# A change to a kernel

A Trainium2 kernel in Tile for eight cores. Each change is traced through the code before it is run; then its result is given, and at the end why.

## The inputs

From the reference program:

~~~python
D_MODEL = 2048
BATCH = 1
SEQ = 256
DEPTH = 2
A_HEADS = 16
A_KV_HEADS = 2
A_HEAD_DIM = 64
WINDOW = 128
B_HEADS = 8
B_HEAD_DIM = 128
CONV_K = 4
DN_CHUNK = 64
C_WIDTH = D_MODEL
C_GROUPS = 8
C_CHUNK = 128
C_GROUP_DIM = C_WIDTH // C_GROUPS
D_FF = -(-8 * D_MODEL // (3 * 256)) * 256
EPS = 1e-6
A_Q = A_HEADS * A_HEAD_DIM
A_KV = A_KV_HEADS * A_HEAD_DIM
B_W = B_HEADS * B_HEAD_DIM
EVEN_IN = A_Q + 2 * A_KV + 4 * B_W + 2 * B_HEADS
MIX_OUT = A_Q + B_W
EVEN_SPLITS = [int(s) for s in np.cumsum([A_Q, A_KV, A_KV, 3 * B_W, B_W, B_HEADS])]
kernel_name = "hybrid_swa_sink_gdn_gmlp_block"
_drawn_inputs = setup_float32
def setup_float32(seed: int = 0) -> dict:
    key = jax.random.key(0)
    ks = jax.random.split(key, 22)
    ne, no = (DEPTH + 1) // 2, DEPTH // 2
    f32 = jnp.float32
    def nrm(k, shape, scale):
        return jax.random.normal(k, shape, f32) * scale
    def gain(k, shape):
        return 1.0 + 0.05 * jax.random.normal(k, shape, f32)
    return {
        "x": nrm(ks[0], (BATCH, SEQ, D_MODEL), 1.0),
        "even_norm": gain(ks[1], (ne, D_MODEL)),
        "even_w_in": nrm(ks[2], (ne, D_MODEL, EVEN_IN), D_MODEL ** -0.5),
        "even_conv": nrm(ks[3], (ne, CONV_K, 3 * B_W), CONV_K ** -0.5),
        "even_a_log": jnp.log(jax.random.uniform(ks[4], (ne, B_HEADS), f32, 1.0, 16.0)),
        "even_dt_bias": nrm(ks[5], (ne, B_HEADS), 0.1),
        "even_sinks": nrm(ks[6], (ne, A_HEADS), 1.0),
        "even_onorm": gain(ks[7], (ne, B_HEAD_DIM)),
        "even_w_out": nrm(ks[8], (ne, MIX_OUT, D_MODEL), MIX_OUT ** -0.5),
        "odd_norm": gain(ks[9], (no, D_MODEL)),
        "odd_w_in": nrm(ks[10], (no, D_MODEL, 2 * C_WIDTH), D_MODEL ** -0.5),
        "odd_ln_g": gain(ks[11], (no, C_WIDTH)),
        "odd_ln_b": nrm(ks[12], (no, C_WIDTH), 0.02),
        "odd_w_s": nrm(ks[13], (no, C_GROUPS, C_CHUNK, C_CHUNK), C_CHUNK ** -0.5),
        "odd_b_s": 1.0 + nrm(ks[14], (no, C_GROUPS, C_CHUNK), 0.1),
        "odd_w_out": nrm(ks[15], (no, C_WIDTH, D_MODEL), C_WIDTH ** -0.5),
        "ffn_norm": gain(ks[16], (DEPTH, D_MODEL)),
        "ffn_w_gate": nrm(ks[17], (DEPTH, D_MODEL, D_FF), D_MODEL ** -0.5),
        "ffn_w_up": nrm(ks[18], (DEPTH, D_MODEL, D_FF), D_MODEL ** -0.5),
        "ffn_w_down": nrm(ks[19], (DEPTH, D_FF, D_MODEL), D_FF ** -0.5),
        "final_norm": gain(ks[20], (D_MODEL,)),
    }
def setup_float32(seed=0):
    import zlib
    import numpy as np
    out = dict(_drawn_inputs(seed))
    spreads = {}
    factors = {'even_dt_bias': 6.187, 'even_sinks': 3.116, 'odd_ln_g': 3.496, 'odd_ln_b': 8.0}
    for name, (base, spread) in spreads.items():
        noise = np.random.default_rng([zlib.crc32(name.encode()), seed]).standard_normal(out[name].shape)
        drawn = base * np.exp(spread * noise) if base else spread * noise
        out[name] = __import__('jax').numpy.asarray(drawn.astype(out[name].dtype))
    for name, factor in factors.items():
        out[name] = (out[name] * factor).astype(out[name].dtype)
    return out
def setup_inputs():
    return {k: jnp.asarray(v).astype(jnp.bfloat16) for k, v in setup_float32(0).items()}
~~~

## The kernel

This version passes the check below. Parts that the changes do not touch are left out, as marked.

~~~python
from contextlib import ExitStack
import ml_dtypes
import numpy as np
import concourse.bass as bass
from concourse import mybir
BF = mybir.dt.bfloat16
F32 = mybir.dt.float32
AF = mybir.ActivationFunctionType
OP = mybir.AluOpType
ALL = ("core_a", "core_b", "hbm")
RG = [list(range(8))]
D = 2048
KT = 16
FF = 704
GW = 2 * FF
EPS = 1e-6
# ... lines 17 to 35 left out
def _tables():
    p = np.arange(128)[:, None]
    f = np.arange(128)[None, :]
    ident = (p == f).astype(np.float32)
    u = (p <= f).astype(np.float32)
    m_tincl = np.where(p <= f, 0.0, NEG)
    m_tstr = np.where(p < f, 0.0, NEG)
    m_lstr = np.where(f < p, 0.0, NEG)
    m_cur = np.where(f <= p, 0.0, NEG)
# ... lines 45 to 47 left out
    tabs = [ident, u, m_tincl, m_lstr, m_tstr, m_cur, s16, s32 - s16, s64 - s32, 1.0 - s64]
    return np.concatenate(tabs, 1).astype(ml_dtypes.bfloat16)
def kernel(tc, ins, outs):
# ... lines 51 to 55 left out
    mm = nc.tensor.matmul
    V, S, G, T = nc.vector, nc.scalar, nc.gpsimd, nc.tensor
    AXX = mybir.AxisListType.X
    HS = [slice(0, 128), slice(128, 256)]
    with ExitStack() as es:
        cst = es.enter_context(tc.sbuf_pool(name="cst", bufs=1))
        wp = es.enter_context(tc.sbuf_pool(name="wp", bufs=1))
        keep = es.enter_context(tc.sbuf_pool(name="keep", bufs=1))
        tmp = es.enter_context(tc.sbuf_pool(name="tmp", bufs=2))
        nc.scalar.preload_act_table_set("natural_log_exp_and_others")
        rb_att = keep.tile([128, 8, 256], BF, name="rb_att")
        rb_gdn_t = keep.tile([128, 2, 8, 128], BF, name="rb_gdn")
        rb_gdn = [rb_gdn_t[:, h] for h in range(2)]
        rb_h = [keep.tile([128, 8, 2, 128], BF, name=f"rb_h{h}") for h in range(2)]
        rb_ss = [[keep.tile([8, 128], F32, name=f"rb_ss{s}_{h}") for s in range(3)] for h in range(2)]
        rb_rs = [[keep.tile([128, 8, 128], BF, name=f"rb_rs{h}{i}") for i in range(2)] for h in range(2)]
        rb_st = [keep.tile([128, 8, 2], F32, name=f"rb_st{h}") for h in range(2)]
        rb_m = [
            rb_att[:].rearrange("p r (i f) -> p r i f", i=2),
# ... lines 75 to 84 stand in the diff
            s = next(sem_it)
            inc = cc.remote_dma_broadcast_einops(dst, src, remote_sem=s, repeat=repeat, rearrange=rearrange)
            cc.wait_inc(s, inc, acquire=[dst])
        hist, hold = [], []
        def wdma(depth, out, in_):
            i = nc.sync.dma_start(out=out, in_=in_)
            if hold:
                tc.add_manual_dep(
                    i.ins,
                    hold.pop().ins.name,
# ... lines 95 to 104 left out
            hist.append(i)
        st1 = es.enter_context(ExitStack())
        act = st1.enter_context(tc.sbuf_pool(name="act", bufs=1))
        psA = st1.enter_context(tc.psum_pool(name="psA", bufs=2))
        psS = st1.enter_context(tc.psum_pool(name="psS", bufs=5))
# ... lines 110 to 113 left out
        xn = [wp.tile([128, D], BF, name=f"xn{h}", offset=O2 + 4096 * h) for h in range(2)]
        xT = wp.tile([128, KT, 256], BF, name="xT", offset=O2 + 12288)
        junk = wp.tile([128, D], BF, name="junk", offset=O2 + 8192)
        tab = cst.tile([128, 10, 128], BF, name="tab")
        nc.sync.dma_start(out=xn[0][:], in_=x[0:128, :])
        vecs = cst.tile([48, 128], BF, name="vecs")
        V.memset(vecs[:], 0.0)
        vecs2 = cst.tile([8, 128], BF, name="vecs2")
        ones_b = cst.tile([128, 256], BF, name="ones_b")
        G.memset(ones_b[:], 1.0)
        ident = cst.tile([128, 128], BF, name="ident")
        G.affine_select(out=ident[:], in_=ones_b[:, 0:128], compare_op=OP.is_equal, fill=0.0, base=0, pattern=[[-1, 128]], channel_multiplier=1)
        ones_f = cst.tile([128, 128], F32, name="ones_f")
        V.memset(ones_f[:], 1.0)
        tabf = cst.tile([128, 2, 128], F32, name="tabf")
        G.affine_select(out=tabf[:, 0, :], in_=ones_f[:], compare_op=OP.is_equal, fill=0.0, base=0, pattern=[[-1, 128]], channel_multiplier=1)
        G.affine_select(out=tabf[:, 1, :], in_=ones_f[:], compare_op=OP.is_ge, fill=0.0, base=0, pattern=[[1, 128]], channel_multiplier=-1)
        identf, uf = tabf[:, 0, :], tabf[:, 1, :]
        nc.scalar.dma_start(out=vecs[0:16, :], in_=ins["even_norm"][0].rearrange("(r n) -> r n", n=128))
        gp_small = cst.tile([128, 8], F32, name="gp_small")
# ... lines 134 to 149 left out
        for i, n in ((0, "k"), (1, "v"), (2, "q"), (3, "qa"), (5, "z")):
            grp[n] = wp.tile([128, KT, 128], BF, name=f"w_{n}", offset=4096 * i)
        w_ka = wp.tile([128, KT, 64], BF, name="w_ka", offset=4096 * 4)
        w_vb = wp.tile([128, KT, 64], BF, name="w_vb", offset=4096 * 6)
        w_ab2 = cst.tile([128, KT, 2], BF, name="w_ab2")
        w_ab = wp.tile([128, KT, 16], BF, name="w_ab", offset=4096 * 6 + 2112)
# ... lines 156 to 168 left out
        wdma(3, tab[:], d_tab[:, :].rearrange("p (a b) -> p a b", b=128))
        ld_grp("q", pid * 128 + 1280)
        ld_grp("v", pid * 128 + 3328)
        wdma(3, w_ka[:], win[:, :, bass.ds((pid // 4) * 64 + 1024, 64)])
        ld_grp("qa", pid * 128)
        ld_grp("z", pid * 128 + 4352)
        lnb = cst.tile([2, 256], BF, name="lnb")
        V.memset(lnb[:], 1.0)
        nc.sync.dma_start(lnb[0:1, :], ins["odd_ln_b"][:, :])
        wsn = cst.tile([128, 128], BF, name="wsn")
# ... lines 179 to 184 stand in the diff
        m_tincl, m_lstr, m_tstr, m_cur = (tab[:, i, :] for i in range(2, 6))
        b16, b32, b64, b128 = (tab[:, i, :] for i in range(6, 10))
        w_o0 = wp.tile([128, KT, 256], BF, name="w_o0", offset=O0)
        def gu_tile(off, n):
            return wp.tile([128, 2, GW], BF, name=n, offset=off)
        gu0 = [gu_tile(O1 + 5632 * i, f"gua_{i}") for i in range(8)]
        w_oi = [wp.tile([128, KT, 256], BF, name=f"w_oi{i}", offset=8192 * i) for i in range(2)]
        w_oo = wp.tile([128, KT, 256], BF, name="w_oo", offset=16384)
        def ld_gu(L, gu, depth, sub=range(8)):
            src = [ins[n][L].rearrange("(t k p) c -> t p k c", p=128, k=2) for n in ("ffn_w_gate", "ffn_w_up")]
            for i in sub:
                depth = min(depth, 2 if L == 0 and i > 4 else 3)
                wdma(depth, gu[i][:, :, 0:FF], src[0][i])
                nc.sync.dma_start(out=gu[i][:, :, FF : FF + 64], in_=src[1][i][:, :, 640:FF])
                wdma(depth, gu[i][:, :, FF + 64 : GW], src[1][i][:, :, 0:640])
        def ld_dn(L):
            for i in range(6):
                n = 128 if i < 5 else 64
                for a in range(2):
                    c = slice(1024 * a, 1024 * a + 1024)
                    wdma(4, dn[i][0:n, c], ins["ffn_w_down"][L, 128 * i : 128 * i + n, c])
        def ld_256(t, src, depth, off=None):
            r = src.rearrange("(j p) c -> p j c", p=128)
            for a in range(4):
                s = slice(4 * a, 4 * a + 4)
                wdma(depth, t[:, s, :], r[:, s, :] if off is None else r[:, s, bass.ds(off, 256)])
        ld_256(w_o0, ins["even_w_out"][0], 3)
        ld_gu(0, gu0, 3)
        epsc = cst.tile([128, 1], F32, name="epsc")
        V.memset(epsc[:], EPS)
        nhalf = cst.tile([128, 1], F32, name="nhalf")
        V.memset(nhalf[:], -0.5)
        ones8 = cst.tile([8, 128], F32, name="ones8")
        V.memset(ones8[:], 1.0 / D)
        ms = tc.manual_schedule(engines={mybir.EngineType.PE, mybir.EngineType.DVE, mybir.EngineType.Activation, mybir.EngineType.Pool})
        ms.__enter__()
        def keep_warm(n):
            p = psS.tile([128, 256], F32, name="ps_s")
            for _ in range(n):
                mm(p[:], ones_b[:, 0:128], ones_b[:], start=True, stop=True)
        warm = psA.tile([128, 256], F32, name="ps_a")
        for i in range(11):
            mm(warm[:], ones_b[:, 0:128], ones_b[:], start=True, stop=True)
        pv = psS.tile([128, 16], BF, name="ps_s")
        T.transpose(pv[:], vecs[0:16, :], ident[0:16, 0:16])
        g_even = cst.tile([128, 16], F32, name="g_even")
        V.tensor_copy(g_even[:], pv[:])
        xps = {}
        for n in ("k", "q", "v"):
            xps[n] = act.tile([128, 259], BF, name=f"xp_{n}")
            if n == "k":
                ka = act.tile([128, 2, 256], BF, name="ka")
                for e in range(2):
                    G.memset(ka[64 * e : 64 * e + 64, 1 - e, :], 0.0)
            G.memset(xps[n][:, 0:3], 0.0)
# ... lines 240 to 243 left out
        for h in range(2):
            S.activation(junk[:], xn[h][:], AF.Square, accum_out=ssx[:, h : h + 1])
        def x_group(h, b):
            p = psS.tile([128, 4, 128], BF, name="ps_s")
            for i in range(4):
                j = 4 * b + i
                T.transpose(p[:, i, :], xn[h][:, 128 * j : 128 * j + 128], ident[:])
            if h == 0 or b < 3:
                V.tensor_tensor(xT[:, 4 * b : 4 * b + 4, HS[h]], p[:], g_even[:, 4 * b : 4 * b + 4].unsqueeze(2).to_broadcast([128, 4, 128]), op=OP.mult)
            else:
                for i in range(4):
                    j = 4 * b + i
                    S.activation(xT[:, j, HS[h]], p[:, i, :], AF.Copy, scale=g_even[:, j : j + 1])
        G.tensor_copy(w_ab2[:, :, 0:1], w_ab[:, :, bass.ds(pid_g, 1)])
        G.tensor_copy(w_ab2[:, :, 1:2], w_ab[:, :, bass.ds(pid_g + 8, 1)])
        pin = {"k": psA.tile([128, 256], F32, name="ps_a")}
        def inproj_k(h):
            for k in range(KT):
                if h == 0 and k == 8:
                    keep_warm(5)
                mm(pin["k"][:, HS[h]], grp["k"][:, k, :], xT[:, k, HS[h]], start=(k == 0), stop=(k == KT - 1))
# ... lines 265 to 268 left out
        V.tensor_scalar(rx[:], ssx[:], 1.0 / D, EPS, op0=OP.mult, op1=OP.add)
        S.activation(rx[:], rx[:], AF.Ln)
        S.activation(rx[:], rx[:], AF.Exp, scale=-0.5)
        ea = act.tile([128, 1], F32, name="ea")
        S.activation(ea[:], gp_small[:, 0:1], AF.Exp)
        for h in range(2):
            V.tensor_scalar_mul(rxd[:, h, :], ident[:], rx[:, h : h + 1])
# ... lines 276 to 278 left out
        pab = psS.tile([128, 2, 2], F32, name="ps_s")
        def ab_mm(h):
            for k in range(KT):
                mm(pab[:, h, :], xT[:, k, HS[h]], w_ab2[:, k, :], start=(k == 0), stop=(k == KT - 1))
            V.tensor_scalar(ab[:, 0, h : h + 1], pab[:, h, 1:2], rx[:, h : h + 1], gp_small[:, 1:2], op0=OP.mult, op1=OP.add)
# ... lines 284 to 286 left out
        pr = psS.tile([128, 2, 128], F32, name="ps_s")
        for h in range(2):
            mm(pr[:, h, :], ones_f[:], rxd[:, h, :], start=True, stop=True)
        S.copy(rx_bc[:], pr[:].rearrange("p a b -> p (a b)"))
        pv2 = psS.tile([128, 48], BF, name="ps_s")
        T.transpose(pv2[:], vecs[:, :], ident[0:48, 0:48])
        gv = cst.tile([128, 48], F32, name="gv")
# ... lines 294 to 296 left out
        def mk_diag(g, eng=V):
            for i in range(4 * g, 4 * g + 4):
                eng.tensor_scalar_mul(diag[:, i, :], ident[:], gv[:, 28 + i : 29 + i])
# ... lines 300 to 302 left out
        def inproj(n, parts=(0, 1, 2, 3)):
            if n not in pin:
                pin[n] = psA.tile([128, 256], F32, name="ps_a")
            for a in parts:
                for k in range(4 * a, 4 * a + 4):
                    mm(pin[n][:], grp[n][:, k, :], xT[:, k, :], start=(k == 0), stop=(k == KT - 1))
            return pin[n]
        def sig(o, c, step):
            if step == 0:
                S.activation(o[:], c[:], AF.Exp, scale=-1.0)
            elif step == 1:
                S.activation(o[:], o[:], AF.Ln, bias=1.0)
            else:
                S.activation(o[:], o[:], AF.Exp, scale=-1.0)
        cs, pcs, sgs = {}, {}, {}
        def conv_x(n):
            xp = xps[n]
            V.tensor_tensor(xp[:, 3:259], pin[n][:], rx_bc[:], op=OP.mult)
        def conv_mm(n, gi):
            pc = psS.tile([128, 256], F32, name="ps_s")
# ... lines 323 to 329 left out
        def conv_out(n):
            o = act.tile([128, 256], BF, name=f"cs_{n}")
            V.tensor_tensor(o[:], pcs[n][:], sgs[n][:], op=OP.mult)
            cs[n] = o
        def l2n(n, scale):
            o = cs[n]
            sq = tmp.tile([128, 256], BF, name="l2sq", tag="th", bufs=8)
            V.tensor_tensor(sq[:], o[:], o[:], op=OP.mult)
            p = psS.tile([128, 256], F32, name="ps_s")
# ... lines 339 to 341 left out
            S.activation(r[:], r[:], AF.Exp, scale=-0.5)
            return r
        def l2n_out(n, r, scale):
            on = act.tile([128, 256], BF, name=n + "T")
            V.scalar_tensor_tensor(on[:], cs[n][:], scale, r[:], op0=OP.mult, op1=OP.mult)
# ... lines 347 to 349 left out
        V.scalar_tensor_tensor(le[:], ab[:], -1.0, ab[:], op0=OP.mult, op1=OP.max)
        S.activation(le[:], le[:], AF.Exp, scale=-1.0)
# ... lines 352 to 354 left out
        V.scalar_tensor_tensor(sp[:], a_raw, 0.0, le[:, 0, :], op0=OP.max, op1=OP.add)
        lbeta = act.tile([128, 2], F32, name="lbeta")
        V.scalar_tensor_tensor(lbeta[:], b_raw, 0.0, le[:, 1, :], op0=OP.min, op1=OP.subtract)
        gpos = act.tile([128, 2], F32, name="gpos")
        V.tensor_scalar(gpos[:], sp[:], ea[:, 0:1], -1.0, op0=OP.mult, op1=OP.mult)
        beta = act.tile([128, 2], F32, name="beta")
        S.activation(beta[:], lbeta[:], AF.Exp)
        hT = keep.tile([128, 2, 256], F32, name="hT")
        conv_x("k")
        mk_diag(0, G)
        mk_diag(2, G)
        va = [act.tile([128, 64], BF, name=f"va{h}") for h in range(2)]
        def va_mm(h):
            p = psS.tile([128, 64], F32, name="ps_s")
            for k in range(KT):
                mm(p[:], xT[:, k, HS[h]], w_vb[:, k, :], start=(k == 0), stop=(k == KT - 1))
            return p
        def inproj_ka(parts):
            if "ka" not in pin:
                pin["ka"] = psA.tile([64, 256], F32, name="ps_a")
            for a in parts:
                for k in range(4 * a, 4 * a + 4):
                    mm(pin["ka"][:], w_ka[:, k, :], xT[:, k, :], start=(k == 0), stop=(k == KT - 1))
        pg = psS.tile([128, 2], F32, name="ps_s")
# ... lines 379 to 382 left out
        V.tensor_tensor(gamlb[:], pg[:], lbeta[:], op=OP.add)
        dec, pgl, decD, exs = [], [], [], []
        def pgl_mm(h):
            pp_ = psS.tile([128, 2, 128], F32, name="ps_s")
            mm(pp_[:, 0, :], gpos[:, h : h + 1].to_broadcast([128, 128]), uf, start=True, stop=True)
            mm(pp_[:, 1, :], gpos[:, h : h + 1].to_broadcast([128, 128]), uf, start=True, stop=False)
            mm(pp_[:, 1, :], lbeta[:, h : h + 1].to_broadcast([128, 128]), identf, start=False, stop=True)
            pgl.append(pp_)
        def decay(h):
            ex = act.tile([128, 3, 128], F32, name=f"ex{h}")
            V.scalar_tensor_tensor(ex[:, 0, :], pgl[h][:, 0, :], -1.0, m_lstr, op0=OP.mult, op1=OP.add)
# ... lines 394 to 433 left out
            p = psS.tile([128, 128], F32, name="ps_s")
# ... lines 435 to 455 left out
        pk = psS.tile([128, 128], BF, name="ps_s")
# ... lines 457 to 462 left out
        G.affine_select(out=wsm[:], in_=wsn[:], compare_op=OP.is_ge, fill=0.0, base=0, pattern=[[-1, 128]], channel_multiplier=1)
        dn = [wp.tile([128, D], BF, name=f"dn_{i}", offset=O2 + 4096 * i) for i in range(6)]
# ... lines 465 to 472 left out
            ps = psS.tile([128, 2, 256], F32, name="ps_s")
# ... lines 474 to 499 left out
            pT = psS.tile([128, 2, 2, 128], BF, name="ps_s")
# ... lines 501 to 512 left out
            pav = psS.tile([128, 128], F32, name="ps_s")
# ... lines 514 to 520 left out
                pd[h] = psS.tile([128, 2, 128], F32, name="ps_s")
# ... lines 522 to 532 left out
                px = psS.tile([128, 2, 128], F32, name="ps_s")
# ... lines 534 to 542 left out
                p = psS.tile([128, 128], F32, name="ps_s")
# ... lines 544 to 549 left out
                p = psS.tile([128, 2, 128], F32, name="ps_s")
# ... lines 551 to 590 left out
        pvv = psS.tile([128, 2, 128], BF, name="ps_s")
        for h in range(2):
            T.transpose(pvv[:, h, :], cs["v"][:, HS[h]], ident[:])
        vb = act.tile([128, 2, 128], BF, name="vb")
        for h in range(2):
            S.activation(vb[:, h, :], pvv[:, h, :], AF.Copy, scale=beta[:, h : h + 1])
        merge_b(2)
        for e in range(2):
            V.tensor_tensor(ka[64 * e : 64 * e + 64, e, :], pin["ka"][:], rx_bc[0:64, :], op=OP.mult)
        inproj("qa", (2,))
        phT = psS.tile([128, 2, 2, 128], BF, name="ps_s")
        for h in range(2):
            for i in range(2):
                T.transpose(phT[:, h, i, :], xres_n[h][:, 128 * i : 128 * i + 128], ident[:])
        pws = psS.tile([128, 8], BF, name="ps_s")
        T.transpose(pws[:], vecs2[:, :], ident[0:8, 0:8])
        gv2 = cst.tile([128, 8], F32, name="gv2")
        g_ffn = [gv2[:, 0:2], gv2[:, 4:6]]
        g_odd = gv2[:, 2:4]
        g_ln = gv2[:, 6:8]
        hg0 = keep.tile([128, 2, 256], F32, name="hg0")
        def pre_gain0(h):
            for i in range(2):
                G.tensor_scalar_mul(hg0[:, i, HS[h]], hT[:, i, HS[h]], g_ffn[0][:, i : i + 1])
        XT = [XX[h][:, 1, :] for h in range(2)]
        p = psS.tile([128, 128], F32, name="ps_s")
# ... lines 617 to 622 left out
        pS = psS.tile([128, 128], F32, name="ps_s")
# ... lines 624 to 626 left out
        V.scalar_tensor_tensor(qa[:], pin["qa"][:], 0.125, rx_bc[:], op0=OP.mult, op1=OP.mult)
        inproj("z", (0,))
        for h in range(2):
            S.copy(hT[:, :, HS[h]], phT[:, h])
        S.copy(gv2[:], pws[:])
        for h in range(2):
            pre_gain0(h)
        p = psS.tile([128, 128], F32, name="ps_s")
        mm(p[:], kbg[:], S1[:], start=True, stop=True)
        rB = act.tile([128, 128], BF, name="rB")
        V.tensor_tensor(rB[:], vb[:, 1, :], p[:], op=OP.subtract)
        QK = []
        for h in range(2):
            p = psS.tile([128, 128], F32, name="ps_s")
            mm(p[:], kT[:, HS[h]], qT[:, HS[h]], start=True, stop=True)
            a = act.tile([128, 128], BF, name=f"QK{h}")
            V.tensor_tensor(a[:], p[:], dec[h][:, 2, :], op=OP.mult)
            QK.append(a)
        att_s(0)
        inproj("z", (1,))
        p = psS.tile([128, 128], F32, name="ps_s")
# ... lines 648 to 651 left out
        V.tensor_tensor(qd[:], qT[:, 128:256], eb[:, 0, :], op=OP.mult)
# ... lines 653 to 658 left out
        gsq = tmp.tile([128, 2, 128], BF, name="gsq", tag="th", bufs=8)
        S.activation(gsq[:], pot[:], AF.Square)
# ... lines 661 to 664 left out
        V.tensor_tensor(zs[:], pin["z"][:], rx_bc[:], op=OP.mult)
        V.tensor_single_scalar(zc[:], zs[:], -40.0, op=OP.max)
        att_s(1)
        pn = psS.tile([128, 256], F32, name="ps_s")
        mm(pn[:], ones_b[:, 0:128], gsq[:].rearrange("p a b -> p (a b)"), start=True, stop=True)
        gr = tmp.tile([128, 256], F32, name="gr", tag="t1k", bufs=6)
        S.activation(gr[:], pn[:], AF.Ln, scale=1.0 / 128, bias=epsc[:, 0:1])
# ... lines 672 to 676 left out
        S.activation(gr[:], gr[:], AF.Exp, scale=-0.5)
# ... lines 678 to 680 left out
        send(rb_att[:, :, HS[0]], att[:, HS[0]], repeat="R p f -> S p R f")
        go = act.tile([128, 256], F32, name="go")
        V.scalar_tensor_tensor(go[:], pot[:].rearrange("p a b -> p (a b)"), g_on, zs[:], op0=OP.mult, op1=OP.mult)
        V.tensor_tensor(go[:], go[:], gr[:], op=OP.mult)
# ... lines 685 to 687 left out
        for h in range(2):
            gs = act.tile([128, 128], BF, name=f"gs{h}")
            last = V.tensor_tensor(gs[:], go[:, HS[h]], zo[:, HS[h]], op=OP.mult)
            send(rb_gdn[h], gs[:], repeat="R p f -> S p R f")
        keep_warm(2)
        att_d(1)
        send(rb_att[:, :, HS[1]], att[:, HS[1]], repeat="R p f -> S p R f")
        keep_warm(9)
        def pre_gain(h, gain):
            for i in range(2):
                S.activation(hg0[:, i, HS[h]], hT[:, i, HS[h]], AF.Copy, scale=gain[:, i : i + 1])
        nc.scalar.preload_act_table_set("gelu_and_others")
        ms.__exit__(None, None, None)
        hold.append(last)
        ld_dn(0)
        st1.close()
        psA = es.enter_context(tc.psum_pool(name="psB", bufs=5))
        psS = es.enter_context(tc.psum_pool(name="psT", bufs=3))
        wq = es.enter_context(tc.sbuf_pool(name="wq", bufs=1))
        a_t = [wq.tile([128, 6, 128], BF, name=f"a_{h}") for h in range(2)]
        for h in range(2):
            G.memset(a_t[h][64:128, 5, :], 0.0)
        rs_t = [wq.tile([128, 2, 8, 128], BF, name=f"rs_{h}") for h in range(2)]
        gu1 = [gu_tile(O0, "gub_0")]
        gu1 += [wq.tile([128, 2, GW], BF, name=f"gub_{i}") for i in range(1, 5)]
        gu1 += [gu_tile(O1 + 5632 * i, f"gub_{i}") for i in range(5, 8)]
# ... lines 714 to 716 left out
        ld_gu(1, gu1, 3)
        sqt = {}
        def publish(h, i, gain, src):
            sb = tmp.tile([128, 128], BF, name="hg", tag="tq", bufs=6)
            V.scalar_tensor_tensor(sb[:], src, gain[:, i : i + 1], hg0[:, i, HS[h]], op0=OP.mult, op1=OP.add)
            send(rb_h[h][:, :, i, :], sb[:], repeat="R p f -> S p R f")
            V.tensor_tensor(hT[:, i, HS[h]], hT[:, i, HS[h]], src, op=OP.add)
            if i == 0:
                sqt[h] = tmp.tile([128, 2, 128], BF, name="hsq", tag="th", bufs=8)
            S.activation(sqt[h][:, i, :], hT[:, i, HS[h]], AF.Square)
        def publish_ss(h, stage, next_gain):
            p = psS.tile([128, 128], F32, name="ps_s")
            for i in range(2):
                mm(p[:], ones_b[:, 0:128], sqt[h][:, i, :], start=(i == 0), stop=(i == 1))
            sr = tmp.tile([1, 128], F32, name="hsr", tag="th", bufs=8)
            S.copy(sr[:], p[0:1, :])
            send(rb_ss[h][stage][:], sr[:], repeat="R p f -> S (R p) f")
            if next_gain is not None:
                pre_gain(h, next_gain)
        def rstd_col(h, stage):
            p = psS.tile([128, 1], F32, name="ps_s")
            mm(p[:], rb_ss[h][stage][:], ones8[:, 0:1], start=True, stop=True)
            c = tmp.tile([128, 1], F32, name="rcol")
            V.tensor_single_scalar(c[:], p[:], EPS, op=OP.add)
            G.tensor_tensor(c[:], c[:], nhalf[:], op=OP.pow)
            return c
        def rstd_dg(c):
            dg = tmp.tile([128, 128], F32, name="rdg", tag="th", bufs=8)
            V.tensor_scalar_mul(dg[:], identf, c[:, 0:1])
            return dg
        def rstd_bc(dg):
            p = psS.tile([128, 128], F32, name="ps_s")
            mm(p[:], ones_f[:], dg[:], start=True, stop=True)
            r = tmp.tile([128, 128], F32, name="rbc", tag="th", bufs=8)
            S.copy(r[:], p[:])
            return r
        KO = [2 * r + i for i in range(2) for r in range(8)]
        def w_out(h, ms_=(0, 1)):
            for m in ms_:
                p = psA.tile([128, 128], F32, name="ps_a")
                for k in [*range(8, KT), *range(8)]:
                    rhs = rb_att[:, k, HS[h]] if k < 8 else rb_gdn[h][:, k - 8, :]
                    mm(p[:], w_o0[:, k, 128 * m : 128 * m + 128], rhs, start=(k == 8), stop=(k == 7))
                publish(h, m, g_ffn[0], p[:])
        QL = [
            [(0, 0), (0, 128), (1, 0), (1, 128)],
            [(0, 256), (0, 384), (1, 256), (1, 384)],
            [(0, 512), (0, 640), (1, 512)],
        ]
        def gu_w(gu, k, g, c):
            t = gu[k // 2]
# ... lines 768 to 782 stand in the diff
            sc = tmp.tile([128, 4, 128], F32, name="ffs", tag="t2k", bufs=3)
# ... lines 784 to 789 stand in the diff
            V.scalar_tensor_tensor(sg[:], sg[:], 1.0, sc[:, 0:2, :], op0=OP.add, op1=OP.mult)
            if q < 2:
                V.scalar_tensor_tensor(a[:, 2 * q : 2 * q + 2, :], sg[:], 0.5, sc[:, 2:4, :], op0=OP.mult, op1=OP.mult)
            else:
                V.scalar_tensor_tensor(a[:, 4, :], sg[:, 0, :], 0.5, sc[:, 2, :], op0=OP.mult, op1=OP.mult)
                V.scalar_tensor_tensor(a[0:64, 5, :], sg[0:64, 1, :], 0.5, us[:], op0=OP.mult, op1=OP.mult)
        def gu_q0(h, gu, ss=None):
            pgu = gu_start(0)
            gu_mm(h, gu, 0, pgu, (0,))
            if ss is not None:
                ss()
            gu_mm(h, gu, 0, pgu, (1, 2, 3))
            return pgu
        def gu_q1(h, gu, stage, p0, mid=None):
            pgu = gu_start(1)
            dg = rstd_dg(rstd_col(h, stage))
            gu_mm(h, gu, 1, pgu, (0, 1))
            if mid is not None:
                mid()
# ... lines 809 to 815 stand in the diff
            return pgu
        dnp = {}
        def dn_mm(h, i, q, ks, last):
            a = a_t[h]
            if ks[0] == 0:
                dnp[i, q] = psA.tile([128, 4, 128], F32, name="ps_a")
            p = dnp[i, q]
            if last:
                for k in ks:
                    w = dn[k][:].rearrange("p (s i f) -> p i s f", i=2, f=128)[:, i, 4 * q : 4 * q + 4, :]
                    mm(p[:], a[:, k, :], w, start=(k == 0), stop=(k == 5))
            else:
                for s in range(4):
                    m = 2 * (4 * q + s) + i
                    for k in ks:
                        mm(p[:, s, :], dn[k][:, 128 * m : 128 * m + 128], a[:, k, :], start=(k == 0 and s == 0), stop=(k == 5 and s == 3))
        def dn_cp(h, i, q):
            dst = rs_t[h][:, i, 4 * q : 4 * q + 4, :]
            if q == 0:
                V.tensor_copy(dst, dnp[i, q][:])
            else:
                S.copy(dst, dnp[i, q][:])
                send(rb_rs[h][i][:], rs_t[h][:, i], rearrange="R p S f -> S p R f")
        def dn_i0(h, last=False):
            for q in range(2):
                dn_mm(h, 0, q, (0, 1, 2, 3), last)
            for q in range(2):
                dn_mm(h, 0, q, (4, 5), last)
                dn_cp(h, 0, q)
        def dn_i1(h, q, last=False):
            dn_mm(h, 1, q, (0, 1, 2, 3, 4, 5), last)
            dn_cp(h, 1, q)
        def tree(h, i, dst):
            r = rb_rs[h][i]
            t4 = tmp.tile([128, 4, 128], BF, name="rt4", tag="t1k", bufs=6)
            V.tensor_tensor(t4[:], r[:, 0:4], r[:, 4:8], op=OP.add)
            t2_ = tmp.tile([128, 2, 128], BF, name="rt2", tag="th", bufs=8)
            V.tensor_tensor(t2_[:], t4[:, 0:2], t4[:, 2:4], op=OP.add)
# ... lines 854 to 859 stand in the diff
                T.transpose(p[:], wsm[:], ident[:])
                V.tensor_copy(wsT[:], p[:])
            elif step == 1:
                p = psS.tile([1, 128], F32, name="ps_s")
                mm(p[:], ones_b[:, 0:1], wsT[:], start=True, stop=True)
                V.tensor_copy(bsrow[0:1, :], p[:])
            else:
                p = psS.tile([128, 2, 128], F32, name="ps_s")
# ... lines 868 to 880 stand in the diff
            jk = tmp.tile([128, 256], BF, name="jk", tag="th", bufs=8)
            S.activation(jk[:], v[:], AF.Square, accum_out=sts[:, 1:2])
            send(rb_st[h][:], sts[:], repeat="R p f -> S p R f")
            return v, rstd_dg(rn)
        def odd_ln(h, v):
            sm = tmp.tile([128, 2], F32, name="sm2")
# ... lines 887 to 896 stand in the diff
            V.tensor_scalar(vh[:], v[:], mu[:, 0:1], mu[:, 3:4], op0=OP.subtract, op1=OP.mult)
            return vh
        def odd_u(h, rn):
            rb = rb_h[h][:].rearrange("p r i f -> p (r i) f")
            us_ = []
            for m in range(2):
# ... lines 903 to 910 stand in the diff
                us_.append(u)
            return us_
        def odd_mix(h, us_, vh):
            pm = psS.tile([128, 2, 128], F32, name="ps_s")
            for m in range(2):
                mm(pm[:, m, :], vh[:, 128 * m : 128 * m + 128], wsT[:], start=True, stop=True)
            for m in range(2):
                mx_ = tmp.tile([128, 128], F32, name="mxd", tag="th", bufs=8)
                mo = tmp.tile([128, 128], BF, name="mo", tag="tq", bufs=6)
                V.scalar_tensor_tensor(mx_[:], pm[:, m, :], g_ln[:, m : m + 1], cpl[:, m, :], op0=OP.mult, op1=OP.add)
                V.tensor_tensor(mo[:], mx_[:], us_[m][:], op=OP.mult)
                send(rb_m[h][:, :, m, :], mo[:], repeat="R p f -> S p R f")
        def odd_out(h):
            rb = rb_m[h].rearrange("p r i f -> p (r i) f")
            for m in range(2):
                p = psA.tile([128, 128], F32, name="ps_a")
                for n, k in enumerate(KO):
                    mm(p[:], w_oo[:, k, 128 * m : 128 * m + 128], rb[:, k, :], start=(n == 0), stop=(n == KT - 1))
                publish(h, m, g_ffn[1], p[:])
        def token_major(h):
            p = psS.tile([128, 2, 128], F32, name="ps_s")
            for i in range(2):
                T.transpose(p[:, i, :], hT[:, i, HS[h]], identf)
            t = wq.tile([128, 2, 128], F32, name=f"hn{h}")
            S.copy(t[:], p[:])
# ... lines 936 to 981 stand in the diff
                tree(h, i, t1[:, i, :])
# ... lines 983 to 996 stand in the diff
            w_out(0)
            w_out(1, (0,))
            publish_ss(0, 0, g_odd)
# ... lines 1000 to 1006 stand in the diff
            dn_i0(0)
            for q in range(2):
                dn_i1(0, q)
            pq[1] = gu_q0(1, gu0)
            odd_stage(0, gu0, 0, 1)
            odd_out(0)
            dn_i1(1, 0)
            dn_i1(1, 1)
            ld_dn(1)
            publish_ss(0, 2, None)
            hn0 = token_major(0)
            pq[0] = gu_q0(0, gu1)
            odd_stage(1, gu1, 2, 0)
            odd_out(1)
            dn_i1(0, 0, True)
            dn_i1(0, 1, True)
            publish_ss(1, 2, None)
            hn1 = token_major(1)
# ... lines 1025 to 1039 stand in the diff
~~~

## The check

Each version is built for the chip and then run in the instruction-level simulator with its race detector on. The run must end, and the outputs must be finite and agree with the reference within bounds. A version can fail by a data race, a semaphore race, a deadlock, NaN or inf, wrong values, a read of memory that it has not written, or a refusal by the build. The simulator fills memory that was never written with NaN and refuses most reads of bytes that still belong to an earlier tile. Tile gives a tile its slot at its first write; tiles of one tag take their slots in the order in which the code first writes them, while other ready work may be reordered; a deadlock over slots is found when the kernel is built.

## Change 1, to the kernel above

~~~diff
--- before.py
+++ after.py
@@ -75,10 +75,10 @@
             rb_gdn_t[:].rearrange("p h r f -> p (h r f)").rearrange("p (r i f) -> p r i f", i=2, f=128),
         ]
         rb_f = [[rb_h[h][:].rearrange("p r i f -> p (r i f)").rearrange("p (i r f) -> p i r f", i=2, f=128)[:, i] for i in range(2)] for h in range(2)]
-        rb_fs = [keep.tile([128, 8, 1], F32, name=f"rb_fs{h}") for h in range(2)]
+        rb_fs = [keep.tile([128, 8, 2 + h], F32, name=f"rb_fs{h}") for h in range(2)]
         shared = [rb_att[:], rb_gdn_t[:]] + [t[:] for t in rb_st + rb_fs + rb_h]
         shared += [t[:] for h in range(2) for t in rb_ss[h] + rb_rs[h]]
-        NSEM = 2 + 2 * (1 + 6 + 3 + 2 + 2 + 1 + 2 + 2 + 1)
+        NSEM = 2 + 2 * (1 + 6 + 3 + 2 + 2 + 1 + 2 + 2 + 1) + 2
         cc = es.enter_context(tc.collective(replica_groups=RG, shared_outs=shared, sems=NSEM))
         sem_it = iter(cc.sems)
         def send(dst, src, repeat=None, rearrange=None):
@@ -179,6 +179,7 @@
         nc.sync.dma_start(wsn[:], ins["odd_w_s"][0, 0])
         bsrow = cst.tile([2, 128], BF, name="bsrow")
         nc.sync.dma_start(bsrow[1:2, :], ins["odd_b_s"][0])
+        gfin_f = cst.tile([128, 256], F32, name="gfin_f")
         gfin = cst.tile([128, 256], BF, name="gfin")
         nc.sync.dma_start(gfin[:], ins["final_norm"][:].partition_broadcast(128))
         u_b = tab[:, 1, :]
@@ -768,15 +769,16 @@
             c += g * (FF + 64)
             return t[:, k % 2, c : c + 128]
         rr = {}
-        def gu_mm(h, gu, q, pgu, idx):
+        def gu_mm(h, gu, q, pgu, idx, ks=range(KT)):
             rb = rb_h[h][:].rearrange("p r i f -> p (r i) f")
             for i in idx:
                 g, c = QL[q][i]
-                for n, k in enumerate(KO):
+                for n in ks:
+                    k = KO[n]
                     mm(pgu[:, i, :], gu_w(gu, k, g, c), rb[:, k, :], start=(n == 0), stop=(n == KT - 1))
         def gu_start(q):
             return psA.tile([128, 4, 128], F32, name="ps_a")
-        def gu_epi(h, q, pgu):
+        def gu_epi(h, q, pgu, mid=None):
             a = a_t[h]
             r = rr[h]
             n = len(QL[q])
@@ -784,6 +786,8 @@
             V.tensor_tensor(sc[:, 0:n], pgu[:, 0:n], r[:].unsqueeze(1).to_broadcast([128, n, 128]), op=OP.mult)
             sg = tmp.tile([128, 2, 128], F32, name="ffg", tag="t1k", bufs=6)
             S.activation(sg[:], sc[:, 0:2, :], AF.Tanh, scale=0.5)
+            if mid is not None:
+                mid()
             if q == 2:
                 us = tmp.tile([64, 128], F32, name="ffu", tag="th", bufs=8)
                 S.copy(us[:], sc[64:128, 1, :])
@@ -809,7 +813,7 @@
             rr[h] = rstd_bc(dg)
             gu_epi(h, 0, p0)
             gu_mm(h, gu, 1, pgu, (2, 3))
-            gu_epi(h, 1, pgu)
+            return pgu
         def gu_q(h, gu, q):
             pgu = gu_start(q)
             gu_mm(h, gu, q, pgu, range(len(QL[q])))
@@ -854,6 +858,7 @@
             V.tensor_tensor(dst, t2_[:, 0], t2_[:, 1], op=OP.add)
         wsT = cst.tile([128, 128], BF, name="wsT")
         cpl = cst.tile([128, 2, 128], F32, name="cpl")
+        G.tensor_scalar_mul(gfin_f[:], gfin[:], float(np.sqrt(D)))
         def odd_w(step):
             if step == 0:
                 p = psS.tile([128, 128], BF, name="ps_s")
@@ -868,13 +873,15 @@
                 for i in range(2):
                     mm(p[:, i, :], lnb[:, 128 * i : 128 * i + 128], bsrow[:], start=True, stop=True)
                 V.tensor_copy(cpl[:], p[:])
-        def odd_v(h):
+        def odd_v(h, epi):
             rb = rb_h[h][:].rearrange("p r i f -> p (r i) f")
             pv_ = psA.tile([128, 256], F32, name="ps_a")
             for n, k in enumerate(KO):
                 mm(pv_[:], rb[:, k, :], w_oi[0][:, k, :], start=(n == 0), stop=(n == KT - 1))
-                if n == 12:
-                    rn = rstd_col(h, 1)
+                if n == 6:
+                    rn = []
+                    epi(lambda: rn.append(rstd_col(h, 1)))
+                    rn = rn[0]
             v = wq.tile([128, 256], F32, name=f"v{h}")
             sts = tmp.tile([128, 2], F32, name="sts")
             S.activation(v[:], pv_[:], AF.Gelu, scale=rn[:, 0:1], accum_out=sts[:, 0:1])
@@ -887,10 +894,9 @@
             V.tensor_reduce(out=sm[:], in_=rb_st[h][:].rearrange("p r f -> p f r"), axis=AXX, op=OP.add)
             mu = tmp.tile([128, 4], F32, name="mu")
             V.tensor_scalar_mul(mu[:, 0:2], sm[:], 1.0 / D)
-            V.tensor_tensor(mu[:, 2:3], mu[:, 0:1], mu[:, 0:1], op=OP.mult)
-            V.tensor_tensor(mu[:, 3:4], mu[:, 1:2], mu[:, 2:3], op=OP.subtract)
-            V.tensor_scalar(mu[:, 3:4], mu[:, 3:4], 0.0, EPS, op0=OP.max, op1=OP.add)
-            G.tensor_tensor(mu[:, 3:4], mu[:, 3:4], nhalf[:], op=OP.pow)
+            V.scalar_tensor_tensor(mu[:, 2:3], mu[:, 0:1], mu[:, 0:1], mu[:, 1:2], op0=OP.mult, op1=OP.subtract)
+            V.tensor_scalar(mu[:, 3:4], mu[:, 2:3], -1.0, 0.0, op0=OP.mult, op1=OP.max)
+            G.tensor_scalar(mu[:, 3:4], mu[:, 3:4], EPS, -0.5, op0=OP.add, op1=OP.pow)
             return mu
         def odd_vh(v, mu):
             vh = tmp.tile([128, 256], BF, name="vh", tag="th", bufs=8)
@@ -903,8 +909,8 @@
                 pu = psA.tile([128, 128], F32, name="ps_a")
                 for k in range(KT):
                     mm(pu[:], w_oi[1][:, k, 128 * m : 128 * m + 128], rb[:, k, :], start=(k == 0), stop=(k == KT - 1))
-                if m == 0:
-                    r = rstd_bc(rn)
+                    if m == 0 and k == 11:
+                        r = rstd_bc(rn)
                 u = tmp.tile([128, 128], F32, name="ou", tag="ou", bufs=4)
                 V.tensor_tensor(u[:], pu[:], r[:], op=OP.mult)
                 S.activation(u[:], u[:], AF.Gelu)
@@ -936,46 +942,73 @@
             return t
         fs_t = {}
         def last_pre(h, hn):
-            p = [psS.tile([128, 128], F32, name="ps_s") for _ in range(2)]
-            for i in range(2):
-                mm(p[i][:], identf, hn[:, i, :], start=True, stop=False)
+            p = []
+            for c, n in ((0, 128), (128, 64), (192, 64)):
+                t = psS.tile([128, n], F32, name="ps_s")
+                mm(t[:], identf, hn[:].rearrange("p i f -> p (i f)")[:, c : c + n], start=True, stop=False)
+                p.append(t)
             return p
-        def last_sum(h, hn, i, acc=None):
+        def last_tail(h, i, src, c, n, dst, last):
+            if h not in fs_t:
+                fs_t[h] = tmp.tile([128, 2 + h], F32, name=f"fs{h}")
+            hf = tmp.tile([128, 128], BF, name="hf", tag="th", bufs=8)
+            V.tensor_tensor(hf[:, 0:n], src, gfin_f[:, c : c + n], op=OP.mult)
+            send(dst, hf[:, 0:n], repeat="R p f -> S p R f")
+            jk = tmp.tile([128, 128], BF, name="jk", tag="th", bufs=8)
+            S.activation(jk[:, 0:n], src, AF.Square, accum_out=fs_t[h][:, i : i + 1])
+            if last:
+                send(rb_fs[h][:], fs_t[h][:], repeat="R p f -> S p R f")
+        def last_sum(h, hn, i):
+            t1 = tmp.tile([128, 128], F32, name="rt1", tag="th", bufs=8)
+            tree(h, i, t1[:])
+            V.tensor_tensor(hn[:, i, :], hn[:, i, :], t1[:], op=OP.add)
+            last_tail(h, i, hn[:, i, :], 128 * i, 128, rb_f[h][i], i == 1)
+        rs_p = rs_t[1][:, 1].rearrange("p r f -> p (r f)").rearrange("p (j r f) -> p j r f", j=2, f=64)
+        rb_p = rb_rs[1][1][:].rearrange("p r f -> p (r f)").rearrange("p (j r f) -> p j r f", j=2, f=64)
+        rf_p = rb_f[1][1].rearrange("p r f -> p (r f)").rearrange("p (j r f) -> p j r f", j=2, f=64)
+        def dn_piece(j):
+            p = psA.tile([128, 8, 64], F32, name="ps_a")
+            for k in range(6):
+                w = dn[k][:].rearrange("p (r s f) -> p s r f", s=4, f=64)[:, 2 + j]
+                mm(p[:], a_t[1][:, k, :], w, start=(k == 0), stop=(k == 5))
+            V.tensor_copy(rs_p[:, j, 0:4], p[:, 0:4])
+            S.copy(rs_p[:, j, 4:8], p[:, 4:8])
+            send(rb_p[:, j], rs_p[:, j], rearrange="R p S f -> S p R f")
+        def last_acc(i, acc):
             if i == 0:
-                fs_t[h] = tmp.tile([128, 2], F32, name="fs")
-            fs = fs_t[h]
-            if acc is None:
-                t1 = tmp.tile([128, 128], F32, name="rt1", tag="th", bufs=8)
-                tree(h, i, t1[:])
-                V.tensor_tensor(hn[:, i, :], hn[:, i, :], t1[:], op=OP.add)
-                src = hn[:, i, :]
+                src, r, c, n, dst = acc[0][:], rb_rs[1][0], 0, 128, rb_f[1][0]
             else:
-                src = acc[i][:]
-                for r in range(8):
-                    mm(src, ident[:], rb_rs[h][i][:, r, :], start=False, stop=(r == 7))
-            hf = tmp.tile([128, 128], BF, name="hf", tag="th", bufs=8)
-            V.tensor_tensor(hf[:], src, gfin[:, 128 * i : 128 * i + 128], op=OP.mult)
-            send(rb_f[h][i], hf[:], repeat="R p f -> S p R f")
-            jk = tmp.tile([128, 128], BF, name="jk", tag="th", bufs=8)
-            S.activation(jk[:], src, AF.Square, accum_out=fs[:, i : i + 1])
-            if i == 1:
-                f1 = tmp.tile([128, 1], F32, name="f1")
-                V.tensor_tensor(f1[:], fs[:, 0:1], fs[:, 1:2], op=OP.add)
-                send(rb_fs[h][:], f1[:], repeat="R p f -> S p R f")
+                src, r, c, n, dst = acc[i][:], rb_p[:, i - 1], 64 + 64 * i, 64, rf_p[:, i - 1]
+            for k in range(8):
+                mm(src, ident[:], r[:, k, :], start=False, stop=(k == 7))
+            last_tail(1, i, src, c, n, dst, i == 2)
         def last_rstd(h):
             s1 = tmp.tile([128, 1], F32, name="s1")
-            V.tensor_reduce(out=s1[:], in_=rb_fs[h][:].rearrange("p r f -> p (f r)"), axis=AXX, op=OP.add)
-            V.tensor_scalar(s1[:], s1[:], 1.0 / D, EPS, op0=OP.mult, op1=OP.add)
-            G.tensor_tensor(s1[:], s1[:], nhalf[:], op=OP.pow)
+            V.tensor_reduce(out=s1[:], in_=rb_fs[h][:].rearrange("p r f -> p (r f)"), axis=AXX, op=OP.add)
+            G.tensor_scalar(s1[:], s1[:], D * EPS, -0.5, op0=OP.add, op1=OP.pow)
             return s1
         def last_out(h, s1):
             of = rs_t[h][:].rearrange("p i r f -> p (i r f)").rearrange("p (r i f) -> p r i f", i=2, f=128)
-            for n, (lo, hi) in enumerate(((0, 4), (4, 8))):
-                V.tensor_scalar_mul(of[:, lo:hi, 0, :], rb_f[h][0][:, lo:hi], s1[:, 0:1])
-                V.tensor_scalar_mul(of[:, lo : lo + 2, 1, :], rb_f[h][1][:, lo : lo + 2], s1[:, 0:1])
-                S.activation(of[:, lo + 2 : hi, 1, :], rb_f[h][1][:, lo + 2 : hi], AF.Copy, scale=s1[:, 0:1])
-                q = nc.sync if n == 0 else nc.scalar
+            def scale(eng, lo, hi):
+                parts = [(of[:, lo:hi, 0, :], rb_f[h][0][:, lo:hi])]
+                if h == 0:
+                    parts.append((of[:, lo:hi, 1, :], rb_f[h][1][:, lo:hi]))
+                else:
+                    parts.append((of[:, lo:hi, 1, :].rearrange("p r (j f) -> p j r f", j=2), rf_p[:, :, lo:hi]))
+                for d, r in parts:
+                    if eng is V:
+                        V.tensor_scalar_mul(d, r, s1[:, 0:1])
+                    else:
+                        S.activation(d, r, AF.Copy, scale=s1[:, 0:1])
+            def store(q, lo, hi):
                 q.dma_start(out=out2[128 * h : 128 * h + 128, 256 * lo : 256 * hi], in_=of[:, lo:hi].rearrange("p r i f -> p (r i f)"))
+            scale(V, 0, 2)
+            store(nc.sync, 0, 2)
+            scale(S, 6, 8)
+            scale(V, 2, 4)
+            store(nc.sync, 2, 4)
+            scale(V, 4, 6)
+            store(nc.scalar, 4, 8)
         def odd_begin(h):
             t1 = tmp.tile([128, 2, 128], F32, name="rt1", tag="t1k", bufs=6)
             for i in range(2):
@@ -983,14 +1016,16 @@
                 publish(h, i, g_odd, t1[:, i, :])
         def odd_stage(h, gu, stage, ho):
             odd_begin(h)
-            gu_q1(ho, gu, stage, pq[ho], lambda: publish_ss(h, 1, g_ffn[1]))
-            v, rn = odd_v(h)
+            pgu = gu_q1(ho, gu, stage, pq[ho], lambda: publish_ss(h, 1, g_ffn[1]))
+            v, rn = odd_v(h, lambda mid: gu_epi(ho, 1, pgu, mid))
             us_ = odd_u(h, rn)
-            pgu = gu_start(2)
-            gu_mm(ho, gu, 2, pgu, (0, 1))
-            odd_mix(h, us_, odd_vh(v, odd_ln(h, v)))
-            gu_mm(ho, gu, 2, pgu, (2,))
-            gu_epi(ho, 2, pgu)
+            pgu2 = gu_start(2)
+            gu_mm(ho, gu, 2, pgu2, (0, 1))
+            vh = odd_vh(v, odd_ln(h, v))
+            gu_mm(ho, gu, 2, pgu2, (2,), range(0, 10))
+            odd_mix(h, us_, vh)
+            gu_mm(ho, gu, 2, pgu2, (2,), range(10, KT))
+            gu_epi(ho, 2, pgu2)
             dn_i0(ho, gu is gu1)
         with tc.manual_schedule(engines={mybir.EngineType.PE, mybir.EngineType.Pool, mybir.EngineType.DVE, mybir.EngineType.Activation}):
             pq = {}
@@ -1000,7 +1035,7 @@
             w_out(1, (1,))
             pq[0] = gu_q0(0, gu0, lambda: publish_ss(1, 0, g_odd))
             odd_w(0)
-            gu_q1(0, gu0, 0, pq[0], lambda: odd_w(1))
+            gu_epi(0, 1, gu_q1(0, gu0, 0, pq[0], lambda: odd_w(1)))
             pgu = gu_q(0, gu0, 2)
             odd_w(2)
             gu_epi(0, 2, pgu)
@@ -1025,15 +1060,15 @@
             pq[1] = gu_q0(1, gu1)
             for i in range(2):
                 last_sum(0, hn0, i)
-            gu_q1(1, gu1, 2, pq[1])
+            gu_epi(1, 1, gu_q1(1, gu1, 2, pq[1]))
             p2 = gu_q(1, gu1, 2)
             s1 = last_rstd(0)
             gu_epi(1, 2, p2)
             last_out(0, s1)
             dn_i0(1, True)
             acc = last_pre(1, hn1)
-            dn_i1(1, 0, True)
-            dn_i1(1, 1, True)
-            for i in range(2):
-                last_sum(1, hn1, i, acc)
+            dn_piece(0)
+            dn_piece(1)
+            for i in range(3):
+                last_acc(i, acc)
             last_out(1, last_rstd(1))
~~~

### Trace

1. The hunks in order.
- `rb_fs`: 8×2 or 8×3 F32. `NSEM` +2.
- New `gfin_f` in `cst`, 1024 bytes.
- `gu_mm` gains `ks`; `gu_epi` gains `mid`; `gu_q1` returns `pgu` without the epilogue.
- New Pool op fills `gfin_f`.
- `odd_v`: epilogue 1 and `rstd_col` move to n == 6.
- `odd_ln`: variance by a fused op, pow by `G.tensor_scalar`.
- `odd_u`: `rstd_bc` moves to k == 11 of m == 0.
- `last_*`: three accumulators for h = 1, `dn_piece`, views `rs_p`, `rb_p`, `rf_p`, tags `fs0`/`fs1`, stores regrouped.
- `odd_stage` splits the third column of `pgu2` around `odd_mix`. The tail is rewired.

2. Semaphores. Old sends: 2 for `rb_att`, 2 for `rb_gdn`, 12 from `publish`, 6 from `publish_ss`, 8 from `dn_cp`, 2 for `sts`, 4 from `odd_mix`, 4 to `rb_f`, 2 to `rb_fs`: 42. The old constant is 2 + 2·20 = 42. New: layer 1 of h = 1 sends `rb_rs[1][0]` once and two pieces instead of one (+1). `last_tail` sends to `rb_f` three times for h = 1 (+1). That makes 44, and `NSEM` is 44. Every send takes its own `next(sem_it)`, so no increment can meet another's wait.

3. Space. Growth is 1024 bytes plus about 96 in `rb_fs`; `fs`/`f1` become `fs0`/`fs1`, still two small tags. The offsets O0 to O2 and several tiles are left out, so the total cannot be formed. Nothing printed shows an overflow.

4. `gfin_f`. It is written by `G.tensor_scalar_mul(gfin_f[:], gfin[:], float(np.sqrt(D)))`, after the DMA that fills `gfin`; `last_tail` reads it much later. `last_rstd` now yields (sum + D·EPS)^-0.5, which is rstd/√D, and the √D inside `gfin_f` restores it. `hf` is BF16, whose relative precision does not change with the factor. Closed.

5. `odd_ln`. `V.scalar_tensor_tensor(mu[:, 2:3], mu0, mu0, mu1, mult, subtract)` gives mean² − E2 = −var. Times −1, max 0, then + EPS and pow −0.5 on Pool. The operands are SBUF F32 with immediates, so Pool touches no PSUM. The kernel already used pow on Pool through `tensor_tensor`; whether the builder takes it as `op1` of a Pool `tensor_scalar` is not stated by the Trainium skill, and no printed rule forbids it. The value is right.

6. `odd_v`. Is `rn` bound when read? `rn = []`, then `epi(lambda: rn.append(...))` runs `gu_epi(ho, 1, pgu, mid)`, which calls `mid()` once; `rn[0]` is the column. The closure sees the list at call time. `pgu` is not rebound, since the third group is `pgu2`. `rr[ho]` was set inside `gu_q1`.

7. Queue order there. PE: mm n = 0..6 into `pv_`, then the `rstd_col` matmul into a `ps_s` bank, then n = 7..15. It waits for `rb_ss[h][1]`, sent by `publish_ss(h, 1, ...)` as `mid` of `gu_q1`, earlier in every core's order. DVE: `sc` reads `pgu`, whose matmuls (2, 3) precede `odd_v`; then the add. No engine waits for a later instruction of its own. `pv_` owns a separate bank, so the intruding `start=True` clears nothing of it.

8. PSUM slots. psA (5): `p0`, `pgu`, `pv_`, `pu`, `pu`, then `pgu2`. `p0` is freed by epilogue 0 and `pgu` by the `sc` write in epilogue 1; both stand before `pgu2` in DVE order. psS (3) order: `rstd_col(ho)`, `publish_ss`, `rstd_bc(ho)`, `rstd_col(h)`, `rstd_bc(rn)`, `pm`. Each fourth tile needs a slot whose reader (V add or S copy) was issued earlier. No cycle.

9. Tag `th` (8). After `rr[ho]`: `jk`, `rdg`, `rbc`, `vh`, two `mxd`, `ffu` are seven. The `sc` read of `r` in epilogue 2 stands before `ffu`. No wait cycle.

10. `odd_u`: at m = 0, k = 11 the broadcast matmul uses a `ps_s` bank; `rn` is the diagonal that `odd_v` wrote before returning. `r` exists before `V.tensor_tensor(u[:], pu[:], r[:])`.

11. Split gate. `gu_mm(..., (2,), range(0, 10))` starts at n = 0, later `range(10, KT)` stops at n = 15; `k = KO[n]` covers all 16. Its `start` clears bits in the bank of columns 0 and 1, whose sums are complete; the Trainium skill's PSUM page says bits, not data, are cleared. `odd_mix` writes another bank. Closed.

12. `dn_piece(j)`. `dn[k]` as (r s f), s = 2 + j: columns 256r + 128 + 64j + f, exactly the i = 1 half. Output 8·64 F32 = 2048 bytes, one bank. `a_t[1][:, 5]` has rows 64..127 zeroed; rows 64..127 of `dn[5]` are not loaded by `ld_dn`. Does that read unwritten bytes? `dn_i0(0, True)` reads the same rows through `dn[k][:]` for k = 5, earlier, and their writer would be among left-out lines; nothing new is read. V copies ranks 0:4 and S 4:8 of one bank; Tile orders same-bank accesses by different engines.

13. Exchange. `rs_p[:, j]` is [128, 8, 64] and `rb_p[:, j]` is [128, 8, 64]; `R p S f -> S p R f` puts rank R's part at row R. Halves j = 0, 1 are contiguous 512-element blocks, disjoint. Could a piece overwrite a peer's layer-0 `tree(1, 1)` input? That peer published its sums afterwards, and layer-1 gate matmuls here needed data derived from every peer's publishes. Ordered.

14. `last_pre`: three `ps_s` tiles hold all three slots through `last_acc`. Do later steps need `ps_s`? `dn_piece` uses psA; `last_acc`, `last_rstd` and `last_out` use none. Each tile is its own bank, so three open groups do not clear each other. Widths 128, 64, 64 at 0, 128, 192 match `c = 64 + 64 * i` for i = 1, 2.

15. `rf_p` aliases `rb_h[1]`. Can a send land while a peer still reads it for `gu_q(1, gu1, 2)`? The first `last_tail(1, ...)` follows matmuls reading all of `rb_rs[1][0]`, which each peer sends after `dn_i0(1, True)`, dependent on its third epilogue. Ordered. `rb_f[1][0]` and the two halves are disjoint.

16. `fs_t[1]` has three columns, each filled by `accum_out` with i = 0, 1, 2; the send comes at `i == 2`. The receiver reduces 8·3 (8·2 for h = 0) elements, all written.

17. `last_out`. For h = 1, `of[:, lo:hi, 1, :]` viewed as [128, 2, 2, 64] matches `rf_p[:, :, lo:hi]`. Written: V 0:2, 2:4, 4:6, S 6:8. Stored: 0:2, 2:4, 4:8; the last waits for both writers. The out columns are disjoint. `of` rewrites `rs_t` after its sends, a dependency tracked on the same tile.

18. No fault was found. The riskiest access is the piecewise write into `rf_p`/`rb_p`, closed for `rb_p` by the peers' publishes, for `rf_p` by the dependency through `rb_rs[1][0]`, and by matching shapes. The residue is the unseen space total and pow as a Pool immediate op. The forecast is a pass.

Verdict before the run: it passes the check (chance of passing: 83 in 100).

### Result

The version was refused by the build.

~~~text
AssertionError: tensor_scalar on nc.gpsimd: op0=add and op1=pow must each be one of bypass, add, subtract, mult, max, min, is_equal, is_gt, is_ge, is_le, is_lt, the Pool engine's TENSOR_SCALAR op set (neuron-cc: NCC_IXCG966 "Instruction engine check failed (Pool)"; a bit-vector op pair is a Vector-engine-only form there, NCC_IBIR766). not_equal and the bit-vector ops run on nc.vector.tensor_scalar; divide, pow, mod and abs_max on neither engine's tensor_scalar
~~~

## Trying a fix

The build stops at a `tensor_scalar` on `nc.gpsimd` whose ops are `op0=add` and `op1=pow`; `pow` is not in the Pool set that the message lists, and the message excludes it from the Vector engine's `tensor_scalar` too. Change 1 wrote that pair twice: on `mu[:, 3:4]` in `odd_ln`, and on `s1[:]` in `last_rstd` with `D * EPS`. Steps 4 and 5 checked the values, and step 5 left the legality of `op1` open. This repair makes the add and the power two instructions. The power goes back to `G.tensor_tensor` with the `nhalf` column, a form that `rstd_col` still uses and that passed before. The add becomes `V.tensor_single_scalar`, also as in `rstd_col`. The fused variance, the clamp at 0 and the folded factor in `gfin_f` stay.

~~~diff
--- before.py
+++ after.py
@@ -897,5 +897,6 @@
             V.scalar_tensor_tensor(mu[:, 2:3], mu[:, 0:1], mu[:, 0:1], mu[:, 1:2], op0=OP.mult, op1=OP.subtract)
             V.tensor_scalar(mu[:, 3:4], mu[:, 2:3], -1.0, 0.0, op0=OP.mult, op1=OP.max)
-            G.tensor_scalar(mu[:, 3:4], mu[:, 3:4], EPS, -0.5, op0=OP.add, op1=OP.pow)
+            V.tensor_single_scalar(mu[:, 3:4], mu[:, 3:4], EPS, op=OP.add)
+            G.tensor_tensor(mu[:, 3:4], mu[:, 3:4], nhalf[:], op=OP.pow)
             return mu
         def odd_vh(v, mu):
@@ -986,5 +987,6 @@
             s1 = tmp.tile([128, 1], F32, name="s1")
             V.tensor_reduce(out=s1[:], in_=rb_fs[h][:].rearrange("p r f -> p (r f)"), axis=AXX, op=OP.add)
-            G.tensor_scalar(s1[:], s1[:], D * EPS, -0.5, op0=OP.add, op1=OP.pow)
+            V.tensor_single_scalar(s1[:], s1[:], D * EPS, op=OP.add)
+            G.tensor_tensor(s1[:], s1[:], nhalf[:], op=OP.pow)
             return s1
         def last_out(h, s1):
~~~

Both refused instructions are gone, and each replacement has a twin in `rstd_col`. The operands are [128, 1] F32 columns in SBUF, the values are unchanged, and no tile, slot or semaphore is added; each place gains one DVE instruction. The remaining risk is a second fault that the refusal hid: the unseen space total, the piecewise exchange through `rb_p` and `rf_p`, or a shape in the regrouped stores. The trace closed the exchange, so a pass is likely. Chance of passing: 83 in 100.

The patched version passed the check.

The run confirms that the build takes both split sites and that the whole version passes the check; the patched version was not run on a chip. The patch cures the fault for the check. It gives up the single Pool instruction at each site, so an epsilon add stays on DVE; Pool could likely hold that add too. The forecast's "Both refused instructions" overstates: the message reports one call.

## Why change 1 failed

The deciding rule comes from the build's message: on Pool, each op of a `tensor_scalar` must belong to that instruction's own set, whatever `tensor_tensor` accepts. Before the change both sites kept to this: a Vector `tensor_scalar` added epsilon, and Pool raised to the power with the `nhalf` tile. The message gives ops, not operands; the `odd_ln` call is likely the one refused, since `odd_stage(0, gu0, 0, 1)` comes before `last_rstd(0)`.

On a chip. The build refuses this version, so no program exists and nothing reaches a chip.

The trace in hindsight. Step 5 went wrong. It reached the exact instruction, wrote that "no printed rule forbids it", and closed with "The value is right" without establishing legality. Step 18 listed the same point as residue and still forecast a pass.

What was assumed is that an op accepted in `tensor_tensor` is also accepted in `tensor_scalar`. The printed code gave a warning: `rstd_col`, the old `odd_ln` and the old `last_rstd` all add EPS on the Vector engine and raise to a power with `G.tensor_tensor(..., nhalf[:], op=OP.pow)`, using a constant tile where an immediate would be simpler. That hints at the limit; the message settles it.

Step 4 examined `last_rstd` only for its scaling and never its op pair, so the second illegal call went unvisited. The semaphore count of 44 in step 2 recounts correctly, and the patched version passes with the remaining parts of the change in place.

To carry over. When a change writes a `tensor_scalar` on Pool, or moves an op into one from another form, check both `op0` and `op1` against that instruction's own op set on that engine, since an op such as `pow` being accepted in `tensor_tensor` says nothing about `tensor_scalar`.
